# A change to a kernel

A Trainium2 kernel in Tile. Each change is traced through the code before it is run; then its result is given, and at the end why.

## The inputs

From the reference program:

~~~python
D_MODEL = 2048
BATCH = 1
SEQ = 512
DEPTH = 1
CHUNK = 64
N_META = 16
D_RWKV = 1024
RWKV_HEAD = 64
N_RWKV_HEADS = D_RWKV // RWKV_HEAD
D_DECAY_LORA = 64
D_AAA_LORA = 64
D_CONV = 1024
CONV_GROUP = 64
CONV_WIDTH = 3
RMS_EPS = 1e-6
LNX_EPS = 64e-5
RW_COLS = 4 * D_RWKV + D_DECAY_LORA + D_AAA_LORA
CV_COLS = 4 * D_CONV
IN_COLS = RW_COLS + CV_COLS
D_MIX = D_RWKV + D_CONV
kernel_name = "hymba_rwkv7_shortconv_block"
_drawn_inputs = setup_inputs
def setup_inputs(seed: int = 0) -> dict:
    key = jax.random.key(seed)
    ks = jax.random.split(key, 20)
    f32 = jnp.float32
    x = jax.random.normal(ks[0], (BATCH, SEQ, D_MODEL), f32)
    meta_tokens = jax.random.normal(ks[1], (N_META, D_MODEL), f32)
    norm_in_g = 1.0 + 0.05 * jax.random.normal(ks[2], (DEPTH, D_MODEL), f32)
    w_in = jax.random.normal(ks[3], (DEPTH, D_MODEL, IN_COLS), f32) * D_MODEL ** -0.5
    mu_shift = jax.random.uniform(ks[4], (DEPTH, RW_COLS), f32)
    w0 = jax.random.uniform(ks[5], (DEPTH, D_RWKV), f32, minval=-6.0, maxval=1.0)
    w_lora_up = jax.random.normal(ks[6], (DEPTH, D_DECAY_LORA, D_RWKV), f32) * D_DECAY_LORA ** -0.5
    a0 = 0.1 * jax.random.normal(ks[7], (DEPTH, D_RWKV), f32)
    a_lora_up = jax.random.normal(ks[8], (DEPTH, D_AAA_LORA, D_RWKV), f32) * D_AAA_LORA ** -0.5
    k_k = 0.85 + 0.05 * jax.random.normal(ks[9], (DEPTH, D_RWKV), f32)
    k_a = 1.0 + 0.05 * jax.random.normal(ks[10], (DEPTH, D_RWKV), f32)
    r_k = 0.1 * jax.random.normal(ks[11], (DEPTH, N_RWKV_HEADS, RWKV_HEAD), f32)
    lnx_g = 1.0 + 0.05 * jax.random.normal(ks[12], (DEPTH, D_RWKV), f32)
    lnx_b = 0.01 * jax.random.normal(ks[13], (DEPTH, D_RWKV), f32)
    conv_w = jax.random.normal(ks[14], (DEPTH, CONV_WIDTH, D_CONV), f32) * CONV_WIDTH ** -0.5
    w_out = jax.random.normal(ks[15], (DEPTH, D_MIX, D_MODEL), f32) * D_MIX ** -0.5
    norm_f_g = 1.0 + 0.05 * jax.random.normal(ks[16], (D_MODEL,), f32)
    return {"x": x, "meta_tokens": meta_tokens, "norm_in_g": norm_in_g, "w_in": w_in,
            "mu_shift": mu_shift, "w0": w0, "w_lora_up": w_lora_up, "a0": a0,
            "a_lora_up": a_lora_up, "k_k": k_k, "k_a": k_a, "r_k": r_k,
            "lnx_g": lnx_g, "lnx_b": lnx_b, "conv_w": conv_w, "w_out": w_out,
            "norm_f_g": norm_f_g}
def setup_inputs(seed=0):
    import zlib
    import numpy as np
    out = dict(_drawn_inputs(seed))
    spreads = {}
    factors = {'w_lora_up': 3.754,
     'a0': 5.063,
     'k_k': 12.272,
     'k_a': 3.761,
     'lnx_g': 3.981,
     'lnx_b': 28.445}
    for name, (base, spread) in spreads.items():
        noise = np.random.default_rng([zlib.crc32(name.encode()), seed]).standard_normal(out[name].shape)
        drawn = base * np.exp(spread * noise) if base else spread * noise
        out[name] = __import__('jax').numpy.asarray(drawn.astype(out[name].dtype))
    for name, factor in factors.items():
        out[name] = (out[name] * factor).astype(out[name].dtype)
    return out
~~~

## The kernel

This version passes the check below. Parts that the changes do not touch are left out, as marked.

~~~python
from contextlib import ExitStack, nullcontext
import numpy as np
import concourse.bass as bass
import concourse.tile as tile
from concourse import mybir
from concourse._compat import with_exitstack
F32 = mybir.dt.float32
F32R = mybir.dt.float32r
I32 = mybir.dt.int32
AF = mybir.ActivationFunctionType
ALU = mybir.AluOpType
AX = mybir.AxisListType
PSUM = bass.MemoryType.PSUM
DRAM = bass.MemoryType.DRAM
P = 128
DM = 2048
KT = DM // P
SEQ = 512
META = 16
L = SEQ + META
CH = 64
NCH = SEQ // CH + 1
LP = NCH * CH
NPAIR = 8
ALPHA = -0.3032653298563167
RMS_EPS = 1e-6
LNX_EPS = 64e-5
C_ID, C_GM, C_BM, C_ON = 0, 128, 384, 512
C_N = 513
V_NG, V_MU, V_W0, V_A0, V_KK, V_KA, V_LG, V_LB, V_RK, V_CW = 0, 16, 49, 57, 65, 73, 81, 89, 97, 105
V_N = 129
BLK = CH * 16 + 16
OPW = 6 * CH
O_AR, O_KK, O_BR, O_X = 0, 128, 256, 320
SCR = NCH * 8 * BLK + 64
FW = dict(
# ... lines 37 to 39 left out
AHEAD, WEIGHTS = 6000, 3000
# ... lines 41 to 61 left out
LX = 576
OUT_SHIFT = 40
def shift_of(what, i, part):
    if what == "out":
        return OUT_SHIFT
    if what in ("B", "gc"):
        return 16
    return 32
@with_exitstack
def hymba_kernel(ctx: ExitStack, tc: tile.TileContext, xt, xtok, front, w_in, w_out, pv, lup, cst, msk, gf, out):
    nc = tc.nc
    ctx.enter_context(tc.manual_schedule(engines={mybir.EngineType.PE}))
    cp = ctx.enter_context(tc.tile_pool(name="cp", bufs=1))
    dp = ctx.enter_context(tc.tile_pool(name="dp", bufs=2, space=DRAM))
    wp = ctx.enter_context(tc.tile_pool(name="wp", bufs=3))
    pvt = cp.tile([P, V_N], F32, name="pvt")
    cs = cp.tile([P, C_N], F32, name="cs")
    ms = cp.tile([P, CH], I32, name="ms")
    mhalf = cp.tile([P, 8], F32, name="mhalf")
    nc.gpsimd.memset(mhalf, -0.5)
    ident = cs[:, C_ID : C_ID + P]
    gmask = cs[:, C_GM : C_GM + 256].rearrange("p (h c) -> p h c", h=2)
    opd = [dp.tile([NCH * P * OPW], F32, tag=f"opd{j}", name=f"opd{j}", bufs=1) for j in range(NPAIR)]
    rbd = [dp.tile([P, SEQ], F32, tag=f"rbd{j}", name=f"rbd{j}", bufs=1) for j in range(NPAIR)]
    gated = [dp.tile([P, SEQ], F32, tag=f"gated{j}", name=f"gated{j}", bufs=1) for j in range(NPAIR)]
    vd = dp.tile([NCH * P * NPAIR * CH], F32, tag="vd", name="vd", bufs=1)
    bd = dp.tile([(NCH - 1) * P * NPAIR * P], F32, tag="bd", name="bd", bufs=1)
    yd = dp.tile([2 * NPAIR * CH, SEQ], F32, tag="yd", name="yd", bufs=1)
    mixd = {j: dp.tile([P, SEQ], F32, tag=f"mixd{j}", name=f"mixd{j}", bufs=1) for j in range(NPAIR, KT)}
    def col(off, i=0):
        return pvt[:, off + i : off + i + 1]
    def rsqrt(y, v):
        nc.gpsimd.tensor_tensor(out=y, in0=v, in1=mhalf[:, 0 : v.shape[1]], op=ALU.pow)
# ... lines 95 to 106 left out
    N_IN = len(stream)
# ... lines 108 to 110 left out
    def parts_of(kind, name):
        t = wp.tile([P, 2 * 512 + 64], F32R, tag="hl", name=name, bufs=6)
        o = shift_of(*kind)
        return t[:, o : o + 512], t[:, o + 512 : o + 1024]
    def kind_of(j):
        if j >= N_IN:
            return "out", 0, 0
        return plan[j % 4] + (j // 4 * 2,) if j < 8 else plan[j // 2] + (j % 2 * 2,)
    def split_w(q, rq, eng):
        what, i, half = kind_of(q // 2)
        hi, lo = parts_of((what, i, half + q % 2), f"w{q}")
        nc.scalar.copy(hi, rq)
        low[q] = eng.tensor_tensor(out=lo, in0=rq, in1=hi.bitcast(F32), op=ALU.subtract).ins
        quarters[q] = (hi, lo)
    def prefetch(upto):
        while state["next"] < min(upto, len(stream) if chain else N_IN):
            j = state["next"]
            raw = chain[j - N_IN] if j >= N_IN else wp.tile([P, 1024], F32, tag="raw", name=f"wr{j}", bufs=3)
            state["dma"] = nc.sync.dma_start(raw, stream[j]).ins
            with tc.high_priority(offset=WEIGHTS):
                for q in range(2):
                    split_w(2 * j + q, raw[:, q * 512 : (q + 1) * 512], nc.vector)
            state["next"] = j + 1
    keep = ctx.enter_context(tc.tile_pool(name="keep", bufs=1, side="right"))
    ph2 = ExitStack()
    cq = ph2.enter_context(tc.tile_pool(name="cq", bufs=1, side="right", reuse_waits="tile"))
    ph1 = ExitStack()
    xp = ph1.enter_context(tc.tile_pool(name="xp", bufs=1))
    xh = xp.tile([P, KT, LX], F32R, name="xh")
    xl = xp.tile([P, KT, LX], F32R, name="xl")
    rs = xp.tile([P, L], F32, name="rs")
    rst = xp.tile([P, 4], F32, name="rst")
    rsx = cq.tile([P, 2 * META], F32, name="rsx")
    la = cq.tile([P, 2, L], F32R, name="la")
    ones = xp.tile([P, P], F32R, name="ones")
    omm = xp.tile([P, 33], F32, name="omm")
    hv = xp.tile([P, 6, 8], F32, name="hv")
    hl = cp.tile([P, 2, 8], F32, name="hl")
    smask = cq.tile([P, NCH, CH], F32, name="smask")
    pm = ph1.enter_context(tc.tile_pool(name="pm", bufs=4, space=PSUM))
    pz = ph1.enter_context(tc.tile_pool(name="pz", bufs=2, space=PSUM))
    pi = ph1.enter_context(tc.tile_pool(name="pi", bufs=1, space=PSUM))
    scr_x = [dp.tile([SCR], F32, tag=f"sx{b}", name=f"sx{b}", bufs=1) for b in range(2)]
    tp = ph1.enter_context(tc.tile_pool(name="tp", bufs=1))
    def tr(name, dt=F32):
        return cq.tile([P, LP], dt, tag="tr", name=name, bufs=5)
    def tm(name):
        return tp.tile([P, LP], F32, tag="tm", name=name, bufs=3)
    warm = tp.tile([P, 1], F32, name="warm")
    nc.gpsimd.memset(warm, 0.0)
    cold = tp.tile([P, P], F32, tag="tm", name="cold", bufs=3)
    nc.vector.memset(cold, 0.0)
    pwarm = pi.tile([P, 512], F32, tag="ser", name="pwarm")
    for n in range(8):
        nc.tensor.matmul(pwarm[:, n % 4 * P : n % 4 * P + P], cold, cold, start=True, stop=True)
    accd = cq.tile([P, L], F32, tag="k", name="accd")
    raw = {}
    def view(tag, n):
        dims = {
            "v": [P, LP], "vs": [P, NCH, CH], "ar": [P, NCH, 2, CH], "bk": [P, NCH, 3, CH], "g": [P, SEQ],
            "r0": [P, SEQ], "xT0": [P, NCH, CH], "xT1": [P, NCH, CH], "e1": [P, NCH, CH + 1], "bt": [P, 2, NCH - 1, CH],
        }.get(tag, [P, 2, NCH, P])
        t = cq.tile(dims, F32, tag=tag, name=f"in_{tag}", bufs=2 if tag[0:2] == "xT" else 1)
        return bass.AP(tensor=t.tensor, offset=t.offset, ap=[list(t.ap[0]), [1, n]])
    def load_x(tag, a, n):
        t = view(tag, n * L)
        nc.sync.dma_start(t.rearrange("p (k l) -> p k l", k=n), xt[:, a : a + n, :])
        for k in range(n):
            raw[a + k] = t[:, k * L : (k + 1) * L]
    def split_x(kt, cols=slice(0, L)):
        gain = ng[:, kt : kt + 1]
        nc.scalar.activation(xh[:, kt, cols], raw[kt][:, cols], AF.Copy, scale=gain)
        return nc.vector.scalar_tensor_tensor(
            out=xl[:, kt, cols], in0=raw[kt][:, cols], scalar=gain, in1=xh[:, kt, cols].bitcast(F32),
            op0=ALU.mult, op1=ALU.subtract,
        ).ins
    def square_x(kt, first=False):
        sq = accd if first else tr(f"sqx{kt}")[:, 0:L]
        nc.scalar.activation(sq, raw[kt], AF.Square)
        if not first:
            nc.vector.tensor_tensor(out=accd, in0=accd, in1=sq, op=ALU.add)
    def load_w(n, tag):
        t = view(tag, 512)
        nc.sync.dma_start(t, stream[n][:, 512:1024])
        return t
    def split_piece(n, a, t):
        hi, lo = quarters[2 * n]
        cols = slice(a, a + t.shape[1])
        nc.scalar.copy(hi[:, cols], t)
        nc.vector.tensor_tensor(out=lo[:, cols], in0=t, in1=hi[:, cols].bitcast(F32), op=ALU.subtract)
# ... lines 201 to 281 left out
    FULL = ((0, 272), (272, L))
    TAIL = ((14, 272), (272, L))
    REAL = ((META, L),)
    HALF, EX = META + SEQ // 2, 2 * META
    WIDE = {"full": (L + EX, L, L + META + 2), "tail": (L + 4, L, L + 2)}
    def copy_meta():
        for o, x, a, b in ((0, xh, META - 2, META), (2, xl, META - 2, META), (4, xh, 0, META - 2), (META + 2, xl, 0, META - 2)):
            nc.scalar.copy(xh[:, :, L + o : L + o + b - a], x[:, :, a:b].bitcast(F32))
    def copy_scale():
        for o, a, b in ((0, META - 2, META), (2, META - 2, META), (4, 0, META - 2), (META + 2, 0, META - 2)):
            nc.scalar.copy(rsx[:, o : o + b - a], rs[:, a:b])
        nc.scalar.copy(rst, rsx[:, 0:4])
# ... lines 294 to 320 left out
    def banks(ranges, name, pool, tag):
        return [pool.tile([P, b - a], F32, tag=tag, name=f"ps_{name}_{r}") for r, (a, b) in enumerate(ranges)]
    def next_banks():
        what, i = plan[state["tile"] + 1]
        return [pm.tile([P, 512], F32, tag="main", name=f"ps_{what}{i}_{r}") for r in range(2)]
# ... lines 326 to 340 left out
    def scaled(ranges, ps, dst, base):
        if len(ranges) == 2 and ps[0].shape[1] == SEQ // 2:
            n = ps[1].shape[1] - SEQ // 2
            e = (tp if n == 4 else cq).tile([P, n], F32, tag=f"ex{n}", name="ex", bufs=2)
# ... lines 345 to 359 left out
    def shift_full(ps, m, name, dst):
        pr = tp.tile([P, L + 1], F32, tag="pr", name=f"pr_{name}", bufs=2)
        nc.gpsimd.memset(pr[:, 0:1], 0.0)
        scaled(FULL, ps, pr, -1)
        sh = tm(f"sh_{name}")[:, 0:L]
        nc.scalar.activation(sh, pr[:, 0:L], AF.Copy, scale=col(V_MU, m))
        for (a, b), d in dst:
            nc.vector.scalar_tensor_tensor(
                out=d, in0=pr[:, a + 1 : b + 1], scalar=omm[:, m : m + 1], in1=sh[:, a:b], op0=ALU.mult, op1=ALU.add
            )
    def shift_real(ps, m, name, dst):
        pr = tp.tile([P, L + 1], F32, tag="pr", name=f"pr_{name}", bufs=2)
        scaled(TAIL, ps, pr, 14)
        sh = tm(f"sh_{name}")[:, 0:SEQ]
        nc.scalar.activation(sh, pr[:, 1 : SEQ + 1], AF.Copy, scale=col(V_MU, m))
        nc.vector.scalar_tensor_tensor(
            out=dst, in0=pr[:, 2 : SEQ + 2], scalar=omm[:, m : m + 1], in1=sh, op0=ALU.mult, op1=ALU.add
        )
    def padded(t):
        return (((0, META), t[:, 0:META]), ((META, L), t[:, CH:LP]))
    def gate(g, name):
        th = tm(f"th_{name}")[:, 0:SEQ]
        nc.scalar.activation(th, g, AF.Tanh, scale=0.5)
        nc.vector.scalar_tensor_tensor(out=g, in0=th, scalar=1.0, in1=g, op0=ALU.add, op1=ALU.mult)
    def use_lora(ps):
        pre = tm("lora_pre")[:, 0:L]
        shift_full(ps, 32, "lora", (((0, L), pre),))
        th = tr("lora_th")[0:64, 0:L]
        al = tr("lora_al")[0:64, 0:L]
        nc.scalar.activation(th, pre[0:64], AF.Tanh)
        nc.vector.tensor_copy(al, pre[64:128])
        for j, t in enumerate((th, al)):
            nc.scalar.copy(la[0:64, j], t)
            nc.vector.tensor_tensor(out=la[64:128, j], in0=t, in1=la[0:64, j].bitcast(F32), op=ALU.subtract)
    got = {}
    def behind_of(what):
        return tc.issue_after(state.pop(what)) if what in state else nullcontext()
    def use(what, i, ps):
        if what == "lora":
            use_lora(ps)
        elif what in ("k", "v"):
            t = cq.tile([P, LP], F32, tag=what, name=f"{what}{i}")
# ... lines 402 to 404 left out
        elif what in ("r", "g"):
            t = cq.tile([P, SEQ], F32, tag=f"r{i % 2}" if what == "r" else "g", name=f"{what}{i}")
# ... lines 407 to 415 left out
        elif what == "h":
# ... lines 417 to 422 left out
            cv = tp.tile([P, SEQ], F32, tag="cw", name=f"cv{i}")
# ... lines 424 to 432 left out
        elif what == "B":
            b = tm(f"b{i}")[:, 0:SEQ] if i else tp.tile([P, SEQ], F32, name="b0")
# ... lines 435 to 438 left out
        else:
            cv = got["h", i]
            g = tm(f"gc{i}")[:, 0:SEQ]
            with behind_of("split"):
                scaled(REAL, ps, g, META)
            gate(g, f"c{i}")
# ... lines 445 to 451 left out
    def token_scale_sums():
        pss = pi.tile([P, 8], F32, tag="misc", name="pss")
        for j, (a, b) in enumerate(((0, 128), (128, 256), (256, 384), (384, 512), (512, L))):
            nc.tensor.matmul(pss[0 : b - a, j : j + 1], accd[:, a:b], cs[:, C_ON : C_ON + 1], start=True, stop=True)
        var = tp.tile([P, 3, 8], F32, tag="nv", name="var0")
        nc.gpsimd.memset(var[:, 0], 1.0)
        for a, b, n in ((0, 4, P), (4, 5, META)):
            nc.vector.tensor_scalar(
# ... lines 460 to 462 left out
        yb = cq.tile([P, 5, P], F32, tag="gt0", name="yb")
        nc.gpsimd.tensor_copy(yb, var[:, 1, 0:5].unsqueeze(2).to_broadcast([P, 5, P]))
        return yb
    def token_scale(yb, part):
        prs = pi.tile([P, 512], F32, tag="misc", name="prs")
        if part == 0:
            for j in range(4):
                nc.tensor.transpose(prs[:, j * P : (j + 1) * P], yb[:, j], ident)
            nc.vector.tensor_copy(rs[:, 0:512], prs)
        else:
            nc.tensor.transpose(prs[:, 0:META], yb[0:META, 4], ident[0:META, 0:META])
            nc.vector.tensor_copy(rs[:, 512:L], prs[:, 0:META])
            copy_scale()
            copy_meta()
    def mains():
        pa = banks(FULL, "lora", pm, "main")
        pb = banks(FULL, "k0", pz, "tz")
        pc = banks(TAIL, "r0", pm, "main")
        pd = [pi.tile([P, SEQ], F32, tag="ser", name="ps_B0")]
        four = ((pa, FULL), (pb, FULL), (pc, TAIL), (pd, REAL))
        for k in range(4):
            for n, (ps, rg) in enumerate(four):
                if k == n == 0:
                    hi, lo = quarters[0]
                    for ww, xx, first in ((hi, xh, True), (lo, xh, False), (hi, xl, False)):
                        for p, (a, b) in zip(ps, rg):
                            nc.tensor.matmul(p, ww[:, 0:P], xx[:, 0, a:b], start=first, stop=False)
# ... lines 490 to 524 left out
    def later(ns, fn):
        pending.append((clock[0] + ns, fn))
        pending.sort(key=lambda e: e[0])
    def run_pending(upto):
        while pending and pending[0][0] <= upto:
            fn = pending.pop(0)[1]
            with tc.issue_after(state["dma"]):
                fn()
    def step():
        t = next(flow, None)
        if t is None:
            run_pending(float("inf"))
        else:
            clock[0] += t
            run_pending(clock[0])
        return t
    def fill(ns):
        while ns > 0:
            seen = len(ready)
            t = step()
            if t is None:
                return
            ns -= t
            if len(ready) > seen:
                ns += FW["evac"]
    def until(*key):
        while key not in ready:
            step()
    def low_rank(i, j, up, w0, name, pad):
        t = tr(name)
        nc.gpsimd.memset(t[:, META:CH], pad)
        hi, lo = up
        for a, b in ((0, 272), (272, L)):
            z = pz.tile([P, b - a], F32, tag="tz", name=f"{name}_{a}")
            nc.tensor.matmul(z, hi[:, j], la[:, j, a:b], start=True, stop=False)
            nc.tensor.matmul(z, lo[:, j], la[:, j, a:b], start=False, stop=True)
            with tc.high_priority(offset=AHEAD):
                if a == 0:
                    nc.scalar.activation(t[:, 0:META], z[:, 0:META], AF.Tanh, bias=w0, scale=0.5)
# ... lines 564 to 567 left out
        return t
    def ahead():
        return tc.high_priority(offset=AHEAD)
    def c3(t):
        return t.rearrange("p (c s) -> p c s", s=CH)
    def lora_up(i):
        raw = cq.tile([P, 2, P], F32, tag="lur", name=f"lur{i}")
        hi = cq.tile([P, 2, P], F32R, tag="luh", name=f"luh{i}")
        lo = cq.tile([P, 2, P], F32R, tag="lul", name=f"lul{i}")
        nc.sync.dma_start(raw, lup[i])
        nc.scalar.copy(hi, raw)
        nc.vector.tensor_tensor(out=lo, in0=raw, in1=hi.bitcast(F32), op=ALU.subtract)
        return hi, lo
    def split(t, name, n):
        hi = tr(f"{name}_h", F32R)[:, 0:n]
        lo = tr(f"{name}_l", F32R)[:, 0:n]
        nc.scalar.copy(hi, t)
        nc.vector.tensor_tensor(out=lo, in0=t, in1=hi.bitcast(F32), op=ALU.subtract)
        return hi, lo
    heads = [(h, slice(64 * h, 64 * h + 64), slice(64 - 64 * h, 128 - 64 * h)) for h in range(2)]
    place = [(i % 2) * 4 + i // 2 for i in range(NPAIR)]
    dd = keep.tile([P, NCH, NPAIR], F32, name="dd")
    def spot(i, row, rows_n, c0, cn, step, o, n):
        d = opd[i]
        return bass.AP(
            tensor=d.tensor, offset=d.offset + (c0 * P + row) * OPW + o, ap=[[OPW, rows_n], [step * P * OPW, cn], [1, n]]
        )
    def stash(i, src, o, n, row=0, rows_n=P, c0=0, cn=NCH, step=1):
        nc.sync.dma_start(spot(i, row, rows_n, c0, cn, step, o, n), src)
    def behind(dst, src):
        with tc.issue_after(state["dma"]):
            nc.sync.dma_start(dst, src)
    def stash_later(ns, *a):
        later(ns, lambda: stash(*a))
    def second_level(z):
        return [t[:, 256:512].rearrange("p (q k s) -> p q k s", q=2, s=32) for t in z]
    def prepare(i):
# ... lines 605 to 607 left out
        ar = cq.tile([P, NCH, 2, CH], F32, tag="ar", name=f"ar{i}")
        bk = cq.tile([P, NCH, 3, CH], F32, tag="bk", name=f"bk{i}")
        e1 = cq.tile([P, NCH, CH + 1], F32, tag="e1", name=f"e1{i}")
        up = lora_up(i)
        fill(FW["start"] if i else 6700)
        tz = low_rank(i, 0, up, hv[:, 0, i : i + 1], f"tz{i}", -1.0)
        ta = low_rank(i, 1, up, hv[:, 1, i : i + 1], f"ta{i}", 0.0)
        nc.gpsimd.tensor_scalar(out=tz, in0=tz, scalar1=1.0, scalar2=None, op0=ALU.add)
        cc = tr(f"cc{i}")
        nc.vector.tensor_tensor_scan(cc, smask.rearrange("p c s -> p (c s)"), tz, 0.0, op0=ALU.mult, op1=ALU.add)
        nc.gpsimd.memset(e1[:, :, 0:1], 1.0)
        nc.scalar.activation(e1[:, :, 1 : CH + 1], c3(cc), AF.Exp, scale=ALPHA)
        e2 = tr(f"e2{i}")
# ... lines 621 to 623 left out
        nc.vector.scalar_tensor_tensor(
            out=bk[:, :, 0], in0=c3(k), scalar=hv[:, 2, i : i + 1], in1=c3(te), op0=ALU.mult, op1=ALU.mult
        )
        nc.scalar.copy(bk[64:128, :, 2], bk[64:128, :, 0])
        nc.gpsimd.tensor_scalar(
            out=ta, in0=ta, scalar1=hv[:, 3, i : i + 1], scalar2=hv[:, 4, i : i + 1], op0=ALU.mult, op1=ALU.add
        )
        nc.vector.scalar_tensor_tensor(
            out=ar[:, :, 0], in0=c3(k), scalar=col(V_KK, i), in1=e1[:, :, 0:CH], op0=ALU.mult, op1=ALU.mult
        )
        nc.vector.tensor_tensor(out=ta, in0=ta, in1=k, op=ALU.mult)
        nc.vector.tensor_tensor(out=bk[:, :, 1], in0=c3(ta), in1=c3(e2), op=ALU.mult)
        nc.gpsimd.tensor_copy(dd[:, :, place[i]], e1[:, :, CH])
        nc.gpsimd.memset(ar[:, 0, 1], 0.0)
        until("r", i)
        r = got["r", i]
        nc.vector.tensor_tensor(
            out=ar[:, 1:NCH, 1], in0=c3(r), in1=e1[:, 1:NCH, 1 : CH + 1], op=ALU.mult
        )
        nc.vector.scalar_tensor_tensor(
# ... lines 644 to 647 left out
        rh, rl = split(r, f"rk{i}", SEQ)
        fill(FW["gram_b" if p else "gram"] + FW["meta"].get(i, 0))
        late = state["step"] > 48
        early = None
        if not p and "levels" in state:
            assert late
            early = next_banks()
            state["out"] = state["levels"].pop(0)(second_level(early))
        gt = cq.tile([P, 2, NCH, P], F32, tag=f"gt{p}", name=f"gt{i}")
        nc.gpsimd.memset(gt[:, :, 0, META:P], 0.0)
        def gram(z, c, c0):
            for h, hs, ho in heads:
                nc.tensor.matmul(
                    z[h][:, c - c0],
                    bk[hs, c, h : h + 2, :].rearrange("p a s -> p (a s)"),
                    ar[hs, c].rearrange("p a s -> p (a s)"),
                    start=True, stop=True,
                )
        def gram_meta():
            z = early or next_banks()
            norms = key_norms(z[0][:, 96 : 96 + NS])
            for h, hs, ho in heads:
                nc.tensor.matmul(
                    z[h][:, 0:META],
                    bk[hs, 0, h : h + 2, :].rearrange("p a s -> p (a s)"),
                    ar[hs, 0, 0, 0:META],
                    start=True, stop=True,
                )
            if p and "levels" in state:
                state["out"] = state.pop("levels").pop(0)(second_level(z))
            with ahead():
                for h in range(2):
                    nc.vector.tensor_tensor(
                        out=gt[:, h, 0, 0:META], in0=z[h][:, 0:META], in1=gmask[:, h, 0:META], op=ALU.mult
                    )
            with ahead():
                nc.scalar.copy(n2, norms)
            if "out" in state:
                state.pop("out")()
            state["banks"] = z
        def key_norms(z):
            for j in range(4):
                nc.tensor.matmul(
                    z[32 * j : 32 * j + 32], cs[:, C_BM + 48 : C_BM + 80], sq[:, j * NS : (j + 1) * NS],
                    start=True, stop=True, tile_position=(0, 32 * j),
                )
            return z
        def masked(z, c0, c1):
            with ahead():
                for h in range(2):
                    nc.vector.tensor_tensor(
                        out=gt[:, h, c0:c1],
                        in0=z[h],
                        in1=gmask[:, h].unsqueeze(1).to_broadcast([P, c1 - c0, P]),
                        op=ALU.mult,
                    )
        NS = LP // 4
        n2 = tr(f"n2{i}")[:, 0:NS]
        if late:
            gram_meta()
        za = [pz.tile([P, 4, P], F32, tag="tz", name=f"g{i}_1_{h}") for h in range(2)]
        zc = [pi.tile([P, 4, P], F32, tag=("misc", "ser")[h], name=f"g{i}_5_{h}") for h in range(2)]
        for c in range(1, NCH):
            gram(za if c < 5 else zc, c, (c - 1) // 4 * 4 + 1)
        if not late:
            gram_meta()
        masked(za, 1, 5)
        masked(zc, 5, 9)
        fill(FW["gram2"] - FW["meta"].get(i, 0))
        zb = pi.tile([P, SEQ], F32, tag="ser", name=f"zb{i}")
        nc.tensor.matmul(zb, ones[:, 0:P], rh, start=True, stop=False)
        nc.tensor.matmul(zb, ones[:, 0:P], rl, start=False, stop=True)
        nc.scalar.copy(r, zb)
        fill(FW["misc"])
        bt = cq.tile([P, 2, NCH - 1, CH], F32, tag="bt", name=f"bt{i}")
        for a in range(2):
            nc.vector.transpose(bt[:, a], bk[:, 0 : NCH - 1, a])
        sg = dp.tile([SCR], F32, tag="sg", name=f"sg{i}")
        sn = dp.tile([2 * LP], F32, tag="sn", name=f"sn{i}")
        sx = scr_x[i % 2]
        def rows(t, h):
            return bass.AP(tensor=t.tensor, offset=t.offset + h * NCH * 4 * BLK, ap=[[CH, CH], [4 * BLK, NCH], [1, CH]])
        def blocks(t):
            return bass.AP(tensor=t.tensor, offset=t.offset, ap=[[BLK, 8 * NCH], [CH, 16], [1, 16]])
        for h in range(2):
            behind(sn[h * LP : (h + 1) * LP].rearrange("(j s) -> j s", s=NS), n2[16 - 16 * h : P : 32])
        for h in range(2):
            behind(rows(sg, h), gt[64 * h : 64 * h + 64, h, :, 0:CH])
        NB = 8 * NCH
        d = cq.tile([NB, 256], F32, tag="d", name=f"d{i}").rearrange("p (s t) -> p s t", t=16)
        stash_later(1500, i, ar.rearrange("p c a s -> p c (a s)"), O_AR, 2 * CH)
        for h, hs, ho in heads:
            stash_later(5500 + 1000 * h, i, gt[ho, h], O_KK, 2 * CH, 64 * h, 64)
            stash_later(7500 + 1000 * h, i, gt[hs, h, :, CH:P], O_BR, CH, 64 * h, 64)
        nd = cq.tile([NB, 16], F32, tag="nd", name=f"nd{i}")
        behind(d, blocks(sg))
        behind(nd, sn.rearrange("(p s) -> p s", s=16))
        y = cq.tile([NB, 256], F32, tag="y", name=f"y{i}").rearrange("p (s t) -> p s t", t=16)
        nc.gpsimd.memset(y, 0.0)
        nc.vector.tensor_scalar(out=nd, in0=nd, scalar1=1e-24, scalar2=None, op0=ALU.max)
        nc.vector.reciprocal(nd, nd)
# ... lines 749 to 751 left out
        tt = cq.tile([NB, 64], F32, tag="tt", name=f"tt{i}")
        nc.vector.tensor_copy(yf[:, 0:256:17], nd)
        nc.vector.tensor_tensor(out=tt[:, 0:8], in0=df[:, 1:256:34], in1=nd[:, 0:16:2], op=ALU.mult)
        nc.vector.tensor_tensor(out=yf[:, 1:256:34], in0=tt[:, 0:8], in1=nd[:, 1:16:2], op=ALU.mult)
        def sub(x, r0, c0, dims):
            return bass.AP(tensor=x.tensor, offset=x.offset + r0 * 16 + c0, ap=[list(x.ap[0])] + dims)
        for m in (2, 4, 8):
            for b in range(16 // (2 * m)):
# ... lines 760 to 778 left out
        xT = cq.tile([P, NCH, CH], F32, tag=f"xT{p}", name=f"xT{i}", bufs=2)
        xo = cq.tile([P, 4, CH], F32, tag=f"xo{p}", name=f"xo{i}", bufs=2)
        def load_inverse():
            for h in range(2):
                nc.sync.dma_start(xT[64 * h : 64 * h + 64], rows(sx, h))
                nc.sync.dma_start(
                    xo[64 - 64 * h : 128 - 64 * h],
                    bass.AP(
                        tensor=sx.tensor, offset=sx.offset + (NCH * 4 * h + 4) * BLK,
                        ap=[[CH, CH], [8 * BLK, 4], [1, CH]],
                    ),
                )
        later((22500 if i == 1 else 20500) if p else 29000, lambda: nc.sync.dma_start(blocks(sx), y))
        later((24500 if i == 1 else 22500) if p else 33000, load_inverse)
        for h, hs, ho in heads:
            for b in range(2):
                for a in range(2):
# ... lines 796 to 808 left out
        vs = cq.tile([P, NCH, CH], F32, tag="vs", name=f"vs{i}")
# ... lines 810 to 820 left out
        fill(FW["vt"])
        return dict(gt=gt, xT=xT, xo=xo, i=i)
    def invert(two):
        first = two[0]["i"]
# ... lines 825 to 827 left out
        def wide(name):
            return tr(name)[:, 0 : 8 * CH].rearrange("p (q k s) -> p q k s", q=2, s=CH)
        xn = [tr(f"xn{t['i']}") for t in two]
        with ahead():
            for q in both:
                state["turned"] = nc.vector.transpose(
# ... lines 834 to 836 left out
        z = [pz.tile([P, 2, 4, CH], F32, tag="tz", name=f"t{first}_{e}") for e in range(2)]
        for q in both:
            for k in range(4):
                for e, c in ((0, 2 * k + 2), (1, 2 * k + 1)):
                    for h, hs, ho in heads:
                        nc.tensor.matmul(
                            z[e][ho if e else hs, q, k], two[q]["gt"][hs, h, c, 0:CH],
                            xn[q][hs, c * CH : (c + 1) * CH], start=True, stop=True,
                        )
        ts_ = [wide(f"ts{first}_{e}") for e in range(2)]
        with ahead():
            for e in range(2):
                nc.scalar.copy(ts_[e], z[e])
        fill(FW["lev"])
        z = [pz.tile([P, 2, 4, CH], F32, tag="tz", name=f"z{first}_{e}") for e in range(2)]
        for q in both:
            xT, xo = two[q]["xT"], two[q]["xo"]
            for k in range(4):
                for h, hs, ho in heads:
                    nc.tensor.matmul(z[0][hs, q, k], ts_[0][hs, q, k], xT[hs, 2 * k + 2], start=True, stop=True)
                for h, hs, ho in heads:
                    nc.tensor.matmul(z[1][hs, q, k], ts_[1][ho, q, k], xo[ho, k], start=True, stop=True)
        quads = [(h, slice(64 * h, 64 * h + 32), slice(64 * h + 32, 64 * h + 64)) for h in range(2)]
        other = [slice(96, 128), slice(32, 64)]
        xm = [cq.tile([P, NCH - 1, 32], F32, tag=f"xm{q}", name=f"xm{two[q]['i']}") for q in both]
        with ahead():
            for q in both:
                xT, xo = two[q]["xT"], two[q]["xo"]
                for e in range(2):
                    nc.vector.copy_predicated(
                        xT[:, 2 - e : NCH : 2], ms.unsqueeze(1).to_broadcast([P, 4, CH]), z[e][:, q]
                    )
                nc.vector.transpose(xm[q], xT[:, 1:NCH, 0:32])
# ... lines 870 to 875 left out
        def level_a(z):
            for q in both:
                for k in range(4):
                    for e, c in ((0, 2 * k + 2), (1, 2 * k + 1)):
                        for h, lo, hi in quads:
                            nc.tensor.matmul(
                                z[e][other[h] if e else hi, q, k], two[q]["gt"][lo, h, c, 32:CH],
                                xm[q][lo, c - 1], start=True, stop=True,
                            )
            return lambda: take_a(z)
        def take_a(z):
            tm_[:] = [cq.tile([P, 2, 4, 32], F32, tag=f"tm{e}", name=f"tm{first}_{e}") for e in both]
            with ahead():
                for e in both:
                    for h, lo, hi in quads:
                        nc.scalar.copy(tm_[e][hi], z[e][hi])
        def level_b(z):
            for q in both:
                xT, xo = two[q]["xT"], two[q]["xo"]
                for k in range(4):
                    for h, lo, hi in quads:
                        nc.tensor.matmul(
                            z[0][lo, q, k], tm_[0][hi, q, k], xT[hi, 2 * k + 2, 32:CH], start=True, stop=True
                        )
                    for h, lo, hi in quads:
                        nc.tensor.matmul(
                            z[1][lo, q, k], tm_[1][other[h], q, k], xo[other[h], k, 32:CH], start=True, stop=True
                        )
            return lambda: take_b(z)
        def take_b(z):
            with ahead():
                for q in both:
                    for e in both:
                        for h, lo, hi in quads:
                            nc.vector.tensor_copy(two[q]["xT"][lo, 2 - e : NCH : 2, 32:CH], z[e][lo, q])
            later(5500, put_inverse)
        def put_inverse():
            for t in two:
                if t["i"] % 2 == 0:
                    stash(t["i"], t["xT"], O_X, CH)
                else:
                    for h, hs, ho in heads:
                        stash(t["i"], t["xT"][hs], O_X, CH, 64 - 64 * h, 64)
        tm_ = []
# ... lines 920 to 923 left out
        for level in (level_a, level_b):
            level([pz.tile([P, 2, 4, 32], F32, tag="tz", name=f"{level.__name__}{first}_{e}") for e in both])()
            fill(FW["lev"] if level is level_a else FW["begin"])
    def load_chunk(ch, c, pairs, ops):
        for i in pairs:
            t = ch.tile([P, OPW], F32, tag=f"ct{i}", name=f"ct{i}_{c}", bufs=2)
            nc.sync.dma_start(t, spot(i, 0, P, c, 1, 1, 0, OPW))
            ops[c, i] = t
    def load_shared(ch, c, ops):
        n = CH * NPAIR * CH
        vn = ch.tile([P, NPAIR, CH], F32, tag="vn", name=f"vn{c}", bufs=2)
        uv = ch.tile([P, 2, NPAIR, CH], F32, tag="uv", name=f"uv{c}", bufs=2)
        bw = ch.tile([P, NPAIR, 2, CH], F32, tag="bw", name=f"bw{c}", bufs=2)
        nc.sync.dma_start(vn, vd[2 * c * n : (2 * c + 2) * n].rearrange("(s j d) -> s j d", j=NPAIR, d=CH))
        for h, hs, ho in heads:
# ... lines 939 to 950 left out
    def recur(ch):
# ... lines 952 to 956 left out
        for c in range(NCH):
            last = c == NCH - 1
            vn, uv, bw = ops[c]
            z = [pz.tile([P, 2, 4, CH], F32, tag="tz", name=f"rz{c}_{e}") for e in range(2)]
# ... lines 961 to 971 left out
            pn = ch.tile([P, 2, 4, CH], F32, tag="pn", name=f"pn{c}", bufs=2)
# ... lines 973 to 989 left out
            if not last:
                zs = pi.tile([P, NPAIR, CH], F32, tag="misc", name=f"zs{c}")
# ... lines 992 to 996 left out
            if c:
                zy = (pi.tile([P, 4, CH], F32, tag="ser", name=f"zy{c}"), z[0][:, 0])
# ... lines 999 to 1011 left out
            if not last:
                new = ch.tile([P, NPAIR, CH], F32, tag="st", name=f"st{c}", bufs=2)
# ... lines 1014 to 1022 left out
    def norm(ch, zs, c):
        nv = ch.tile([P, 4, NPAIR], F32, tag="nv", name=f"nv{c}", bufs=2)
        yc = ch.tile([P, NPAIR, CH], F32, tag="yc", name=f"yc{c}", bufs=2)
        yt = ch.tile([P, NPAIR * CH], F32, tag="yt", name=f"yt{c}", bufs=2)
        def spread(j):
            return nv[:, j].unsqueeze(2).to_broadcast([P, NPAIR, CH])
# ... lines 1029 to 1042 left out
        def put():
            for b in range(4):
                nc.sync.dma_start(
                    bass.AP(
                        tensor=yd.tensor,
                        offset=yd.offset + (b // 2) * NPAIR * CH * SEQ + (c - 1) * CH + 32 * (b % 2),
                        ap=[[SEQ, 32], [32 * SEQ, 2 * NPAIR], [1, 32]],
                    ),
                    yt[32 * b : 32 * b + 32].rearrange("p (t s) -> p t s", s=32),
                )
# ... lines 1053 to 1058 left out
    with tc.tile_pool(name="ch", bufs=1, side="right", reuse_waits="tile") as ch:
        recur(ch)
    pp = ctx.enter_context(tc.tile_pool(name="pp", bufs=1, side="right", reuse_waits="tile"))
    mix = [pp.tile([P, 4, SEQ], F32, tag=f"R{m}", name=f"mix{m}") for m in range(4)]
# ... lines 1063 to 1066 left out
    gp = pt.enter_context(tc.tile_pool(name="gp", bufs=1, side="right", reuse_waits="tile"))
    parts = {}
    HT = SEQ // 2
    T0, T1 = slice(0, HT), slice(HT, SEQ)
    def split_mix(j):
        n = HT if j < NPAIR else SEQ
        parts[j] = [pp.tile([P, n], F32R, name=f"m{a}{j}") for a in range(2)]
        mh, ml = parts[j]
        raw = mix[j // 4][:, j % 4]
        if j < NPAIR:
            rb = gp.tile([P, SEQ], F32, tag="rb", name=f"rb{j}", bufs=3)
            gg = gp.tile([P, SEQ], F32, tag="gg", name=f"gg{j}", bufs=3)
# ... lines 1079 to 1092 left out
    def quarter(k, tk, q):
        return mix[2 * k + q][:, :, tk]
    def sums(q):
        a11, a21, a12, a22 = quarter(0, T0, q), quarter(0, T1, q), quarter(1, T0, q), quarter(1, T1, q)
        nc.vector.tensor_tensor(out=a22, in0=a22, in1=a21, op=ALU.subtract)
        nc.vector.tensor_tensor(out=a21, in0=a11, in1=a21, op=ALU.subtract)
        nc.vector.scalar_tensor_tensor(out=a11, in0=a22, scalar=-1.0, in1=a11, op0=ALU.mult, op1=ALU.subtract)
        nc.vector.scalar_tensor_tensor(out=a12, in0=a11, scalar=-1.0, in1=a12, op0=ALU.mult, op1=ALU.subtract)
# ... lines 1101 to 1109 left out
    px = ctx.enter_context(tc.tile_pool(name="px", bufs=1, side="right", reuse_waits="tile"))
    def new_chain(half, g):
        return (px if g < 3 else pw).tile([P, 1024], F32, tag=f"X{g}", name=f"x{half}{g}")
# ... lines 1113 to 1122 left out
    pw = ctx.enter_context(tc.tile_pool(name="pw", bufs=1, reuse_waits="tile"))
    po = ctx.enter_context(tc.tile_pool(name="po", bufs=8, space=PSUM, reuse_waits="tile"))
    ssq = pw.tile([P, 4, 5], F32, name="ssq")
    fv = pw.tile([P, 4, 3], F32, name="fv")
    sform = {
        (f, q): [pw.tile([P, 4, HT], F32R, tag=f"{f}{q}{a}", name=f"{f}{q}{a}") for a in range(2)]
        for q in range(2) for f in forms
    }
    xa = [pw.tile([P, 1024], F32, name=f"xa{t}") for t in range(4)]
    def split_form(f, q):
        k, tk = forms[f]
        x = mix[k + q][:, :, tk]
        hi, lo = sform[f, q]
        nc.scalar.copy(hi, x)
        nc.vector.tensor_tensor(out=lo, in0=x, in1=hi.bitcast(F32), op=ALU.subtract)
    LEFT = {"M1": 0, "M2": T0, "M7": "S3", "Q6": "S5", "P5": "S1", "P4": T1, "M3": "S4"}
# ... lines 1139 to 1144 left out
    U = {unit: u for u, unit in enumerate(units)}
    right, straight, last_low = {}, {}, {}
    def left(prod, jj, part, s):
        w = LEFT[prod]
        tk = slice(s * P, (s + 1) * P)
        if isinstance(w, str):
            return sform[w, jj // 4][part][:, jj % 4, tk]
        if w == 0:
            return parts[jj][part][:, tk]
        return parts[NPAIR + jj][part][:, w][:, tk]
    def rows_of(half, k, col, g):
        return w_out[2 * half + col, 4 * k + g]
    def begin_chain(half, g):
        if half or g == 3:
            chain[g] = new_chain(half, g)
        nc.sync.dma_start(chain[g], rows_of(half, 0, 0, g))
    def request(half, k, col, g):
        t = wp.tile([P, 1024], F32, tag="raw", name=f"wo{half}{k}{col}{g}", bufs=3)
        state["dma"] = nc.sync.dma_start(t, rows_of(half, k, col, g)).ins
        straight[half, k, col, g] = t
    def add_by_transfer(half, k, col, g):
        nc.gpsimd.dma_start(chain[g], rows_of(half, k, col, g), accum_op=ALU.add)
    def add(t, *block):
        x, y = straight[block], t()
        nc.vector.tensor_tensor(out=y, in0=y, in1=x, op=ALU.add)
    def add_behind(t, *block):
        with tc.issue_after(last_low["M7", block[-1]]):
            add(t, *block)
# ... lines 1173 to 1186 left out
    def here(t, n):
        return xa[t][:, n * 512 : (n + 1) * 512] if n < 2 else xb[n - 2][:, t]
    def onto(t, n, ps, op):
        h = here(t, n)
        nc.vector.tensor_tensor(out=h, in0=h, in1=ps, op=op)
    def squares(t, n, part=None):
        o = slice(0, 512) if part is None else slice(256 * part, 256 * part + 256)
        sq = pw.tile([P, 512], F32, tag="sqj", name=f"sqj{n}_{t}_{part}")
        j = (0, 1, 3, 2)[n] + (part or 0)
        nc.scalar.activation(sq[:, o], here(t, n)[:, o], AF.Square, scale=DM**-0.5, accum_out=ssq[:, t, j : j + 1])
    def gain(t, n, eng, o=slice(0, 512)):
        h = here(t, n)[:, o]
        eng.tensor_tensor(out=h, in0=h, in1=gfb[:, n * 512 : (n + 1) * 512][:, o], op=ALU.mult)
    def product(unit, bank, s_):
        half, prod, g = unit
        for s in s_:
            for q in range(2):
                jj = 2 * g + q
                hi, lo = right[unit, q]
                for n, (m, w) in enumerate(((0, hi), (1, hi), (0, lo))):
                    nc.tensor.matmul(
                        bank[s], left(prod, jj, m, s), w, start=(jj == 0 and n == 0), stop=(jj == 7 and n == 2)
                    )
    shared = []
    def close(half, prod, z):
        n = 2 * half
        if prod == "M1":
            shared[:] = [pw.tile([P, 512], F32, tag=f"sh{s}", name=f"sh{half}{s}") for s in range(2)]
# ... lines 1215 to 1240 left out
    def at(u, fn, *args):
        calls.setdefault(max(u, -1), []).append((fn, args))
    def load_xa(t):
        behind(xa[t], xtok[t * P : (t + 1) * P, 0:1024])
    xb, gfs = [], []
    def load_xb(m):
        xb.append(pp.tile([P, 4, 512], F32, tag=f"R{2 + m}", name=f"xb{m}"))
        c = 1024 + 512 * m
        behind(xb[m], xtok[:, c : c + 512].rearrange("(t p) c -> p t c", p=P))
    def load_gain():
        gfs.append(pp.tile([P, 4, 512], F32, tag="R0", name="gfb").rearrange("p a b -> p (a b)"))
        behind(gfs[0], gf.partition_broadcast(P))
    def gain(t, n, eng, o=slice(0, 512)):
        h = here(t, n)[:, o]
        eng.tensor_tensor(out=h, in0=h, in1=gfs[0][:, n * 512 : (n + 1) * 512][:, o], op=ALU.mult)
    def split_home(g):
        f = ("S1", "S3", "S4", "S5")[g]
        tiles = [
            pw.tile([P, 4, HT], F32R, tag=f"{f}0{a}", name=f"home{g}{a}").rearrange("p a b -> p (a b)") for a in range(2)
        ]
        split_unit(
            (1, "M2", g), passing(1, 1, 0, g),
            [(tiles[0][:, 512 * q : 512 * q + 512], tiles[1][:, 512 * q : 512 * q + 512]) for q in range(2)],
        )
    def passing(*block):
        return lambda: straight[block]
    def chained(g):
        return lambda: chain[g]
# ... lines 1269 to 1307 left out
    def gains(g, ns):
        with tc.issue_after(last_low[g]):
            for n in ns:
                gain(n // 2, n % 2, nc.vector)
# ... lines 1312 to 1317 left out
    LATE = {"M1": 2, "M7": 2, "M3": 2, "Q6": 3}
    z = {}
    for u, unit in enumerate(units):
# ... lines 1321 to 1325 left out
        if g == 0:
            z[prod] = [po.tile([P, 512], F32, tag="o", name=f"{prod}{half}{s}") for s in range(2)]
# ... lines 1328 to 1334 left out
    def row_part(t, n):
        w = fv[:, t, 0:1]
        nc.vector.tensor_reduce(out=w, in_=ssq[:, t, 0:n], op=ALU.add, axis=AX.X)
        nc.vector.tensor_scalar(out=w, in0=w, scalar1=RMS_EPS, scalar2=None, op0=ALU.add)
    scales = {}
    def row_scale(t, n, eng=nc.gpsimd):
        f = fv[:, t]
        w, v, r = f[:, 0:1], f[:, 1:2], f[:, 2:3]
        eng.tensor_scalar(out=v, in0=ssq[:, t, n : n + 1], scalar1=w, scalar2=None, op0=ALU.add)
        rsqrt(r, v)
        scales[t] = r
    def finish(t, ns):
        r = scales[t]
        o = out[t * P : (t + 1) * P]
        for n in ns:
            if n:
                x, a, b = here(t, n), 512 * n, 512 * n + 512
                nc.vector.scalar_tensor_tensor(out=x, in0=x, scalar=r, in1=gfb[:, a:b], op0=ALU.mult, op1=ALU.mult)
            else:
                x, a, b = xa[t], 0, 1024
                nc.scalar.activation(x, x, AF.Copy, scale=r)
            nc.sync.dma_start(o[:, a:b], x)
    def finish_last(t):
        r = scales[t]
        o = out[t * P : (t + 1) * P]
        nc.vector.tensor_scalar(out=here(t, 2), in0=here(t, 2), scalar1=r, scalar2=1.0, op0=ALU.mult, op1=ALU.mult)
        nc.sync.dma_start(o[:, 1024:1536], here(t, 2))
        nc.scalar.activation(here(t, 0), here(t, 0), AF.Copy, scale=r)
        nc.scalar.dma_start(o[:, 0:512], here(t, 0))
        nc.gpsimd.tensor_scalar(out=here(t, 3), in0=here(t, 3), scalar1=r, scalar2=1.0, op0=ALU.mult, op1=ALU.mult)
        nc.vector.tensor_scalar(out=here(t, 1), in0=here(t, 1), scalar1=r, scalar2=1.0, op0=ALU.mult, op1=ALU.mult)
        nc.sync.dma_start(o[:, 512:1024], here(t, 1))
        nc.scalar.dma_start(o[:, 1536:DM], here(t, 3))
    with tc.manual_schedule(engines={mybir.EngineType.DVE, mybir.EngineType.Activation, mybir.EngineType.Pool}):
        end = po.tile([P, 512], F32, tag="o", name="end")
# ... lines 1370 to 1383 left out
        ends = [po.tile([P, 256], F32, tag="o", name=f"end{part}") for part in range(2)]
# ... lines 1385 to 1412 left out
    def cols(a):
        return np.asarray(a).reshape(-1, P).T
    def swapped(a, first, last):
        a = np.array(cols(a))
        a[:, first:last] = np.roll(a[:, first:last], CH, 0)
        return a
# ... lines 1419 to 1437 left out
def kernel(**inputs):
# ... lines 1439 to 1442 left out
    for name, a in _layout(inputs).items():
        a = np.ascontiguousarray(a)
        arrays[f"in_{name}_dram"] = a
        args.append(
            nc.dram_tensor(f"in_{name}_dram", a.shape, mybir.dt.from_np(a.dtype), kind="ExternalInput").ap()
        )
    args.append(nc.dram_tensor("out_0_dram", (SEQ, DM), F32, kind="ExternalOutput").ap())
# ... lines 1450 to 1454 left out
~~~

## The check

Each version is built for the chip and then run in the instruction-level simulator with its race detector on. The run must end, and the outputs must be finite and agree with the reference within bounds. A version can fail by a data race, a semaphore race, a deadlock, NaN or inf, wrong values, a read of memory that it has not written, or a refusal by the build. The simulator fills memory that was never written with NaN and refuses most reads of bytes that still belong to an earlier tile. Tile gives a tile its slot at its first write; tiles of one tag take their slots in the order in which the code first writes them, while other ready work may be reordered; a deadlock over slots is found when the kernel is built.

## Change 1, to the kernel above

~~~diff
--- before.py
+++ after.py
@@ -654,15 +654,28 @@
             early = next_banks()
             state["out"] = state["levels"].pop(0)(second_level(early))
         gt = cq.tile([P, 2, NCH, P], F32, tag=f"gt{p}", name=f"gt{i}")
+        HC = CH // 2
+        g5 = gt.rearrange("p h c (a t) -> p h c a t", a=2)
+        m4 = gmask.rearrange("p h (a t) -> p h a t", a=2)
+        bl = cq.tile([P, NCH - 1, 3, HC], F32, tag="bl", name=f"bl{i}")
+        nc.scalar.copy(bl, bk[:, 1:NCH, :, 0:HC])
+        nc.gpsimd.memset(gt.rearrange("p h c (a t) -> p (h c) a t", a=2)[:, :, :, 0:HC], 0.0)
         nc.gpsimd.memset(gt[:, :, 0, META:P], 0.0)
-        def gram(z, c, c0):
-            for h, hs, ho in heads:
-                nc.tensor.matmul(
-                    z[h][:, c - c0],
-                    bk[hs, c, h : h + 2, :].rearrange("p a s -> p (a s)"),
-                    ar[hs, c].rearrange("p a s -> p (a s)"),
-                    start=True, stop=True,
-                )
+        def gram_late(z):
+            for c in range(1, NCH):
+                for h, hs, ho in heads:
+                    nc.tensor.matmul(
+                        z[h][:, c - 1], bk[hs, c, h : h + 2, :].rearrange("p a s -> p (a s)"), ar[hs, c, :, HC:CH],
+                        start=True, stop=True,
+                    )
+        def gram_first(z):
+            for n in range((NCH - 1) // 2):
+                for x in range(2):
+                    for h, hs, ho in heads:
+                        nc.tensor.matmul(
+                            z[h][64 * x : 64 * x + 64, n], bl[hs, 2 * n + x, h : h + 2].rearrange("p a s -> p (a s)"),
+                            ar[hs, 2 * n + x + 1, :, 0:HC], start=True, stop=True,
+                        )
         def gram_meta():
             z = early or next_banks()
             norms = key_norms(z[0][:, 96 : 96 + NS])
@@ -692,27 +705,40 @@
                     start=True, stop=True, tile_position=(0, 32 * j),
                 )
             return z
-        def masked(z, c0, c1):
+        def masked_late(z):
             with ahead():
                 for h in range(2):
                     nc.vector.tensor_tensor(
-                        out=gt[:, h, c0:c1],
+                        out=g5[:, h, 1:NCH, :, HC:CH],
                         in0=z[h],
-                        in1=gmask[:, h].unsqueeze(1).to_broadcast([P, c1 - c0, P]),
+                        in1=m4[:, h, :, HC:CH].unsqueeze(1).to_broadcast([P, NCH - 1, 2, HC]),
                         op=ALU.mult,
                     )
+        def masked_first(z):
+            with ahead():
+                for h in range(2):
+                    for x in range(2):
+                        for a in range(2):
+                            rows_in = slice(64 * x + 32 * a, 64 * x + 32 * a + 32)
+                            rows_out = slice(64 * a, 64 * a + 32)
+                            nc.vector.tensor_tensor(
+                                out=g5[rows_out, h, 1 + x : NCH : 2, :, 0:HC],
+                                in0=z[h][rows_in],
+                                in1=m4[rows_out, h, :, 0:HC].unsqueeze(1).to_broadcast([32, (NCH - 1) // 2, 2, HC]),
+                                op=ALU.mult,
+                            )
         NS = LP // 4
         n2 = tr(f"n2{i}")[:, 0:NS]
         if late:
             gram_meta()
-        za = [pz.tile([P, 4, P], F32, tag="tz", name=f"g{i}_1_{h}") for h in range(2)]
-        zc = [pi.tile([P, 4, P], F32, tag=("misc", "ser")[h], name=f"g{i}_5_{h}") for h in range(2)]
-        for c in range(1, NCH):
-            gram(za if c < 5 else zc, c, (c - 1) // 4 * 4 + 1)
+        za = [pz.tile([P, NCH - 1, 2, HC], F32, tag="tz", name=f"g{i}_1_{h}") for h in range(2)]
+        zc = [pi.tile([P, (NCH - 1) // 2, 2, HC], F32, tag=("misc", "ser")[h], name=f"g{i}_5_{h}") for h in range(2)]
+        gram_late(za)
         if not late:
             gram_meta()
-        masked(za, 1, 5)
-        masked(zc, 5, 9)
+        gram_first(zc)
+        masked_late(za)
+        masked_first(zc)
         fill(FW["gram2"] - FW["meta"].get(i, 0))
         zb = pi.tile([P, SEQ], F32, tag="ser", name=f"zb{i}")
         nc.tensor.matmul(zb, ones[:, 0:P], rh, start=True, stop=False)
~~~

### Trace

1. The hunks in order.
 - Hunk 1a adds views `g5` of `gt` and `m4` of `gmask`, a new `cq` tile `bl` (tag "bl", [128, 8, 3, 32] F32), a ScalarE copy into it from `bk`, and a GpSimd memset of the columns 0:32 of each half of `gt`.
 - Hunk 1b replaces `gram` by `gram_late` (columns 32:64 of both `ar` halves, full 128 rows) and `gram_first` (columns 0:32, rows 0:32 of each `bk` block, two chunks stacked on partitions).
 - Hunk 2 replaces `masked` by `masked_late` and `masked_first`.
 - Hunk 2 also reshapes `za` to [128, 8, 2, 32] and `zc` to [128, 4, 2, 32], with the same tags "tz", "misc" and "ser", and reorders the calls around `gram_meta`.

2. Views. `gt` is [128, 2, 9, 128], so `g5` is [128, 2, 9, 2, 64]. `gmask` is [128, 2, 128], so `m4` is [128, 2, 2, 64]. The last dim splits 128 = 2 x 64, and `(h c)` merges because h strides 9*128. These are pure index changes and hold.

3. Who writes what `bl` reads? The new line is `nc.scalar.copy(bl, bk[:, 1:NCH, :, 0:HC])`. Its source covers partitions 0 to 127, chunks 1 to 8, blocks 0, 1 and 2, columns 0 to 31. The printed writers of `bk` are:
 - `out=bk[:, :, 0]`, all partitions, block 0;
 - `out=bk[:, :, 1]`, all partitions, block 1;
 - `nc.scalar.copy(bk[64:128, :, 2], bk[64:128, :, 0])`, block 2 on partitions 64 to 127 only.
 Block 2 on partitions 0 to 63 has no printed writer. Could an older reader show that it must be written? The removed `gram` read `bk[hs, c, h : h + 2, :]`: for h=0 blocks 0 and 1 on partitions 0 to 63, for h=1 blocks 1 and 2 on partitions 64 to 127. The transposes read `bk[:, 0 : NCH - 1, a]` for a in 0 and 1. `gram_meta` reads the same blocks per head as `gram`. So the passing code never needed that corner, and the new copy is its first reader.

4. Could left-out lines fill it? Lines 605 to 607 stand before `bk` is created. Lines 621 to 623 stand between `e2` and the block 0 write. Lines 644 to 647 finish a `scalar_tensor_tensor` whose printed neighbours concern `r`. They cannot be read here. The explicit half-range 64:128 of the block 2 copy indicates that the lower half is left empty on purpose.

5. What do those bytes hold for i=0? Tag "bk" has one buffer, and `view("bk", n)` offers the same tag to early loads as `in_bk`. Whether or not such a load occurred, the new tile `bk0` has not written partitions 0 to 63 of block 2. The bytes are either NaN fill or still belong to `in_bk`. For i=1 they would not have been written by `bk1` either. The read is unconditional, on every pair: 64 partitions x 8 chunks x 32 columns. The unread result in `bl[0:64, :, 2]` does not matter numerically, since `gram_first` takes `bl[hs, 2 * n + x, h : h + 2]`, blocks 0 and 1 for h=0. The read itself is the fault.

6. `gram_late`. Trip c=1: `z[h][:, 0]`, [128, 2, 32], stationary 64 x 128, moving `ar[hs, 1, :, 32:64]`, 64 columns. Trip c=5: column block 4. Trip c=8: block 7, ending at 8*64*4 = 2048 bytes, exactly one bank. Each matmul has `start=True, stop=True`; the Trainium skill's PSUM page says that clears flag bits over the bank, not data, so earlier blocks survive.

7. `gram_first`. n=0, x=0: `bl` index 0 is chunk 1, and `ar` index 2*0+0+1 = 1, which agree. n=1, x=1: `bl` index 3 is chunk 4, `ar` index 4. n=3, x=1: `bl` index 7 is chunk 8, `ar` index 8. Output partitions are 64x to 64x+63, block n of four, 1024 bytes. Do two row tiles write one bank? For bank `zc[h]` every contraction is on partitions 64h to 64h+63, one row tile per bank; no collision arises from that.

8. `masked_first`. Rows 64x+32a hold block a, s in 0:32, of chunk 1+2n+x. The output `g5[64a:64a+32, h, 1 + x : 9 : 2, :, 0:32]` has chunks 1,3,5,7 or 2,4,6,8, four entries matching n=0..3. The mask rows 64a to 64a+31 match s. `in0` is PSUM and `in1` SBUF, so there is one PSUM tensor and one SBUF tensor: the two-SBUF-input quadrant clause does not apply, and starts are multiples of 32.

9. Rows s in 32:64 for t in 0:32 are now the memset zeros. A causal mask makes those zeros; it is built in left-out lines, but the block inverse and chunk order point to causality. The memset over all of `gt` columns 0:32 comes before the mask writes in program order, and Tile tracks write after write. For chunk 0, the memset covers columns 0:32 and 64:96, the old one columns 16:128, and `gram_meta` writes 0:16 after both.

10. Order with `gram_meta`. In the early case it now runs between `gram_late` and `gram_first`; `za` and `zc` are separate banks from `early` or `next_banks()` in `pm`. All tiles of "tz", "misc" and "ser" are written in the order they appear, and `zb` takes "ser" after `masked_first` reads `zc[1]`. No cycle appears: the PE never needs a mask of this pair before `gram_first`.

11. Space. `bl` adds 8*3*32*4 = 3072 bytes per partition to `cq`. Tiles in the left-out lines prevent a total, and the printed phase-one tiles already fill most of SBUF, so a refusal for space stays a possibility that cannot be settled.

12. Weighing. Indices, banks and masks of the new gram agree. The copy into `bl` is certain to touch `bk[0:64, 1:9, 2, 0:32]`, which no printed line writes, in the first `prepare`. The read is expected to be refused before any value matters. A refusal for space would come earlier but is only possible. The forecast is a read of memory that the tile has not written.

Verdict before the run: it reads memory that it has not written, or goes out of bounds (chance of passing: 8 in 100).

### Result

The version read memory that it had not written, or went out of bounds.

~~~text
RuntimeError: Attempt to read data for sbuf tensor bk0_773 (id: 91) accessed memory that's potentially conflicting with
  - in_bk_159 (line 173, id: 30)
~~~

## Trying a fix

Steps 3 and 5 found this fault. The message names `bk0_773` (id 91) as the tensor read and `in_bk_159` (id 30, line 173, the `cq.tile` in `view`) as the earlier owner of the bytes. The repair copies only the blocks that each head reads.

~~~diff
--- before.py
+++ after.py
@@ -659,5 +659,6 @@
         m4 = gmask.rearrange("p h (a t) -> p h a t", a=2)
         bl = cq.tile([P, NCH - 1, 3, HC], F32, tag="bl", name=f"bl{i}")
-        nc.scalar.copy(bl, bk[:, 1:NCH, :, 0:HC])
+        for h, hs, ho in heads:
+            nc.scalar.copy(bl[hs, :, h : h + 2], bk[hs, 1:NCH, h : h + 2, 0:HC])
         nc.gpsimd.memset(gt.rearrange("p h c (a t) -> p (h c) a t", a=2)[:, :, :, 0:HC], 0.0)
         nc.gpsimd.memset(gt[:, :, 0, META:P], 0.0)
~~~

The two copies read blocks 0 and 1 on partitions 0 to 63 and blocks 1 and 2 on 64 to 127, all written, and fill exactly what `gram_first` reads. Space is unchanged and one ScalarE instruction is added per pair. The first fault may have hidden a later one: the zeros for rows 32 to 63 assume a causal mask, built in left-out lines, which `level_a` supports. Passing is likely. Chance of passing: 82 in 100.

The patched version passed the check.

The run confirms that the per-head copies remove the unwritten read, and that nothing behind it fails the check; the patched version was not run on a chip. The patch cures the fault and keeps the new gram whole, at one more ScalarE copy per pair. `bl` keeps its third block, so `bl[0:64, :, 2]` and `bl[64:128, :, 0]` are neither written nor read. No other printed place needs mending.

## Why change 1 failed

The rule, from the check's terms, is that most reads of bytes still belonging to an earlier tile are refused, here this copy's, whether or not the value is used later. The removed `gram` protected these lines: it took `bk[hs, c, h : h + 2, :]`, only blocks that are written on that head's partitions.

On a chip the stale elements would land in `bl[0:64, :, 2]`, which the h=0 matmul, using `h : h + 2`, does not read. By the code, only the checker objects.

The trace in hindsight. Steps 3 and 5 decided it. The result bears on step 5's doubt between NaN fill and `in_bk`: at least some of the bytes belonged to `in_bk`. Step 4 rested on left-out lines, and the message agrees with its reading. Step 9 rested on left-out lines for causality; the patched version keeps the zero memset, so its values held in the simulator. Step 11's doubt about space is closed: the patched version keeps `bl` at 3072 bytes per partition and was built.

To carry over. When a change replaces per-head reads by one copy over the full partition range, check for each block of the source which partitions its writers cover. A corner that nobody later uses is still read by the copy.
